# A change to a kernel

A Trainium2 kernel in raw Bass. Each change is traced through the code before it is run; then its result is given, and at the end why.

## The inputs

From the reference program:

~~~python
D_MODEL = 1024
BATCH = 1
SEQ = 1024
DEPTH = 1
N_MIXERS = 3
PLE_DIM = 256
EPS = 1e-6
ATTN_HEADS = 16
ATTN_KV_HEADS = 4
ATTN_HEAD_DIM = 64
WINDOW = 128
ATTN_BLOCK = 128
CONV_WIDTH = 31
SSM_EXPAND = 2
SSM_D_INNER = SSM_EXPAND * D_MODEL
SSM_HEAD_DIM = 64
SSM_HEADS = SSM_D_INNER // SSM_HEAD_DIM
SSM_GROUPS = 8
SSM_STATE = 128
SSM_CONV = 4
SSM_CHUNK = 128
MLP_HIDDEN = 4 * D_MODEL
kernel_name = "hybrid_swa_conformer_ssd_trunk"
~~~

The reference program's inputs, by name, type and shape:

~~~text
x: float32 [1, 1024, 1024]
p: float32 [1, 1, 1024, 256]
mix_norm_g: float32 [1, 1024]
mlp_norm_g: float32 [1, 1024]
ple_norm_g: float32 [1, 1024]
a_wqkv: float32 [1, 1024, 1536]
a_q_norm_g: float32 [1, 64]
a_k_norm_g: float32 [1, 64]
a_sinks: float32 [1, 16]
a_wo: float32 [1, 1024, 1024]
b_w_pw1: float32 [0, 1024, 2048]
b_b_pw1: float32 [0, 2048]
b_w_dw: float32 [0, 31, 1024]
b_b_dw: float32 [0, 1024]
b_ln_g: float32 [0, 1024]
b_ln_b: float32 [0, 1024]
b_w_pw2: float32 [0, 1024, 1024]
b_b_pw2: float32 [0, 1024]
c_w_in: float32 [0, 1024, 6176]
c_w_conv: float32 [0, 4, 4096]
c_b_conv: float32 [0, 4096]
c_dt_bias: float32 [0, 32]
c_A_log: float32 [0, 32]
c_D: float32 [0, 32]
c_norm_g: float32 [0, 2048]
c_w_out: float32 [0, 2048, 1024]
m_w1: float32 [1, 1024, 4096]
m_w2: float32 [1, 4096, 1024]
ple_w_proj: float32 [1, 256, 1024]
ple_w_gate: float32 [1, 1024, 1024]
~~~

## The kernel

This version passes the check below. Parts that the changes do not touch are left out, as marked.

~~~python
from contextlib import ExitStack
import concourse.bass as bass
from concourse import mybir
F32 = mybir.dt.float32
F32R = mybir.dt.float32r
U32 = mybir.dt.uint32
ALU = mybir.AluOpType
ACT = mybir.ActivationFunctionType
AX = mybir.AxisListType
P = 128
BANK = 512
EPS = 1e-6
WARM_UP = 26
HI, LO = 0, 1
# ... lines 15 to 30 left out
def trunk_layer(nc, x, x_first, x_turned, p_turned, mlp_g, ple_g, wqkv, sinks, wo, w1, w2, w_proj, w_gate, out):
    T, D = x.shape
    H = sinks.shape[0]
    HD = wo.shape[0] // H
    QKV = wqkv.shape[1]
    KV = (QKV // HD - H) // 2
    G = H // KV
    NB = T // P
    KT = D // P
# ... lines 40 to 53 left out
    with ExitStack() as ctx:
        def sem(name):
            return ctx.enter_context(nc.semaphore(name))
        def sb(name, shape, dt, where=ctx):
            return where.enter_context(nc.sbuf_tensor(name, shape, dt))
# ... lines 59 to 66 left out
        wo_raw = sb("wo_raw", [P, KT, D], F32)
# ... lines 68 to 72 left out
        gain = sb("gain", [P, D], F32)
# ... lines 74 to 82 left out
        NH = {"k": KV, "q0": H // 2, "q8": H // 2}
# ... lines 84 to 86 left out
        nmax = sb("nmax", [P, 2, G], F32)
        rmax = sb("rmax", [P, 2, G], F32)
        denom = sb("denom", [P, 2, G], F32)
        rden = sb("rden", [P, 2, G], F32)
        row_eps = sb("row_eps", [P, 1], F32)
        sb("to_line", [P, 48 + KT + 2], F32)
        in_a = ExitStack()
        xT = sb("xT", [P, 2, KT, P], F32R, in_a)
# ... lines 95 to 116 stand in the diff
        uT_f = sb("uT_f", [P, 2, KT, T], F32, first_uT)
        first_uT.close()
        uT = sb("uT", [P, 2, KT, T], F32R, in_b)
# ... lines 120 to 126 stand in the diff
        act_buf = sb("act_buf", [P, 2, BANK], F32, in_b)
        in_b.close()
        sig = act_buf
        xt = x_cols[:, 0:D].rearrange("p (k n) -> p k n", k=KT)
# ... lines 131 to 136 stand in the diff
        wo_s = WA[:].rearrange("p (s k n) -> p s k n", s=2, k=KT)
        w1_s = WB[:].rearrange("p (s k n) -> p s k n", s=2, k=KT)
        ORDER = (4, 5, 6, 7, 0, 1, 2, 3)
        g0_s = WA[:, 8192:16384].rearrange("p (s k n) -> p s k n", s=2, k=KT)
        free_uT = uT[:].rearrange("p s k n -> p (s k n)")
        free_uT_f = uT_f[:].rearrange("p s k n -> p (s k n)")
        u_late = WA[:, 0:8192].rearrange("p (s k n) -> p s k n", s=2, k=KT)
        wp_s = free_uT[:, 8192:12288].rearrange("p (s k n) -> p s k n", s=2, k=PT)
        eT = free_uT[:, 12288:16384].rearrange("p (s k n) -> p s k n", s=2, k=PT)
        u_raw = free_uT_f[:, 0:4096].rearrange("p (k n) -> p k n", k=KT)
# ... lines 147 to 259 left out
            return sum(1 for x in posts if x[0] <= j)
        pv_bank = ps[7]
        def proj_bank(X, b, par):
            if X == "q8" and isinstance(b, int) and b == 0:
# ... lines 264 to 269 stand in the diff
        gain_in = sem("gain_in")
        x_in = sem("x_in")
        row_moved = [sem(f"row_moved{i}") for i in range(8)]
# ... lines 273 to 284 left out
        wb_in = [sem(f"wb_in{k}") for k in range(KT)]
# ... lines 286 to 299 left out
        var_ready = {X: sem(f"{X}_var_ready") for X in PARTS}
        rstd_ready = {X: sem(f"{X}_rstd_ready") for X in PARTS}
        normed = {X: sem(f"{X}_normed") for X in PARTS}
# ... lines 303 to 309 stand in the diff
        v_hi = sem("v_hi")
        v_ready = sem("v_ready")
        scores_ready = sem("scores_ready")
        wrapped = sem("wrapped")
# ... lines 314 to 324 left out
        attended = sem("attended")
        oT_hi = sem("oT_hi")
# ... lines 327 to 378 left out
        def stand(eng, s, value):
            eng.wait_ge(s, value)
            if not isinstance(value, int):
                eng.sem_inc(passed, 1)
        def wait(eng, s, value):
            if not isinstance(value, int) or value > 0:
                eng.wait_ge(s, value)
# ... lines 386 to 418 left out
        def _(sp):
# ... lines 420 to 440 left out
            sp.dma_start(gain[:], mlp_g.partition_broadcast(P)).then_inc(gain_in, 16)
# ... lines 442 to 547 left out
            for n in range(R2, len(units)):
                load_unit(n)
                if units[n] == (7, 1):
# ... lines 551 to 555 left out
                    sp.dma_start(gain[:], ple_g.partition_broadcast(P)).then_inc(gain_in, 16)
# ... lines 557 to 584 left out
        def _(pool):
# ... lines 586 to 591 left out
            def row_norm(squares, var_sem, rstd_sem, b):
                stand(pool, squares, b + 1)
                pool.tensor_scalar(row_var[:], row_ssq[:], 1.0 / D, EPS, ALU.mult, ALU.add).then_inc(var_sem, 1)
                pool.wait_ge(var_sem, b + 1)
                pool.tensor_tensor(row_rstd[:], row_var[:], half[:, 0:1], ALU.pow).then_inc(rstd_sem, 1)
            def x_norm(b):
                stand(pool, x_squared, b + 1)
                pool.tensor_scalar(row_var[:], row_ssq[:], 1.0 / D, EPS, ALU.mult, ALU.add).then_inc(x_var, 1)
                pool.wait_ge(x_var, b + 1)
                pool.tensor_tensor(row_rstd[:], row_var[:], half[:, 0:1], ALU.pow).then_inc(x_rstd, 1)
                pool.tensor_scalar(row_eps[:], row_var[:], EPS, 1.0, ALU.mult, ALU.mult).then_inc(x_eps, 1)
                stand(pool, x_eps, b + 1)
            def scale_x(b):
                pool.wait_ge(xt_in, 16 * b + 16)
                pool.tensor_tensor(xt, xt, mix_col.unsqueeze(2).to_broadcast([P, KT, P]),
                                   ALU.mult).then_inc(x_scaled, 1)
            def head_norm(X, b):
                stand(pool, summed[X], b + 1)
                pool.tensor_scalar(var[X][:], ssq[X][:], 1.0 / HD, row_eps[:], ALU.mult, ALU.add).then_inc(var_ready[X], 1)
                pool.wait_ge(var_ready[X], b + 1)
                pool.tensor_tensor(rstd[X][:], var[X][:], half[:, 0:NH[X]], ALU.pow).then_inc(rstd_ready[X], 1)
            pool.memset(kT[:].bitcast(F32), 0.0).then_inc(zeros_ready, 1)
            pool.memset(vprev[:], 0.0).then_inc(zeros_ready, 1)
# ... lines 615 to 618 left out
            pool.iota(dist[:], pattern=[[-1, 2 * P]], base=P, channel_multiplier=1,
                      allow_small_or_imprecise_dtypes=True).then_inc(dist_step, 1)
            pool.wait_ge(dist_step, 1)
            pool.affine_select(out=dist[:], in_=dist[:], compare_op=ALU.is_ge, fill=0.0,
                               base=P, pattern=[[-1, 2 * P]], channel_multiplier=1).then_inc(dist_step, 1)
            pool.wait_ge(dist_step, 2)
            pool.affine_select(out=dist[:], in_=dist[:], compare_op=ALU.is_ge, fill=0.0,
                               base=-1, pattern=[[1, 2 * P]], channel_multiplier=-1).then_inc(dist_step, 1)
            pool.wait_ge(dist_step, 3)
            pool.tensor_tensor(dist[:, 0:P], dist[:, 0:P], dist[:, P:2 * P], ALU.add).then_inc(dist_step, 1)
            pool.wait_ge(dist_step, 4)
            pool.affine_select(out=dist[:, P:2 * P], in_=dist[:, P:2 * P], compare_op=ALU.is_ge, fill=-1e3 * MASKED,
                               base=0, pattern=[[-1, P]], channel_multiplier=1).then_inc(dist_step, 1)
            pool.wait_ge(dist_step, 5)
            def bias_of(h, cols, ready):
                slope = 2.0 ** (-8.0 * (h + 1) / H)
                pool.tensor_scalar(bias[:, h, :], dist[:, cols], -slope, 1.0, ALU.mult, ALU.mult).then_inc(ready, 1)
            for h in range(H):
                if h == 11:
                    x_norm(0)
                    head_norm("k", 0)
                if h == 14:
                    head_norm("q0", 0)
# ... lines 642 to 651 stand in the diff
                    stand(pool, pv_done, 4 * b)
                copy(vz[:, 0, HI, :], vprev[:]).then_inc(dv_moved, 1)
            def keep_v(b):
                stand(pool, v_ready, 2 * b + 2)
                copy(vprev[:], vnext[:]).then_inc(dv_moved, 1)
            def mask_probs(t):
                stand(pool, pT_hi, t + 1)
                pool.affine_select(out=pT[:, HI, 0, :], in_=pT[:, HI, 1, :].bitcast(F32), compare_op=ALU.is_gt, fill=0.0,
                                   base=0, pattern=[[0, G], [-1, P]], channel_multiplier=1).then_inc(pT_masked, 1)
                stand(pool, pT_ready, t + 1)
                pool.affine_select(out=pT[:, LO, 0, :], in_=pT[:, LO, 1, :].bitcast(F32), compare_op=ALU.is_gt, fill=0.0,
                                   base=0, pattern=[[0, G], [-1, P]], channel_multiplier=1).then_inc(pT_masked, 1)
            def place_sinks(n, j):
                t, i = 4 * n + j, j % 2
                if not isinstance(t, int) or t >= 2:
                    stand(pool, exps_done, t - 1)
                pool.tensor_scalar(probs[:, i, :, P], sink[:, G * j:G * j + G], 1.0, 1.0, ALU.mult,
                                   ALU.mult).then_inc(sink_placed, 1)
            def body(n, last=False):
                head_norm("q8", n)
                place_sinks(n, 1)
                mask_probs(4 * n - 1)
                if not last:
                    x_norm(n + 1)
                    if not (isinstance(n, int) and n == NB - 2):
                        scale_x(n + 2)
                place_sinks(n, 2)
                dv_hi_part(n)
                mask_probs(4 * n)
                if not last:
                    head_norm("q0", n + 1)
                    keep_v(n)
                place_sinks(n, 3)
                if not last:
# ... lines 686 to 692 stand in the diff
            pool.wait_ge(consts_in, 16)
            place_sinks(0, 0)
# ... lines 695 to 702 stand in the diff
                if j == 0:
                    place_sinks(0, 2)
                if j == 1:
                    x_norm(1)
# ... lines 707 to 711 left out
                    keep_v(0)
                if j == 2:
                    head_norm("k", 1)
                    mask_probs(1)
# ... lines 716 to 724 stand in the diff
                row_norm(h_squared, h_var, h_rstd, b)
            with pool.Fori(NB, 2 * NB) as b:
                row_norm(h_squared, h_var, h_rstd, b)
        @block.scalar
        def _(act):
            def hi_unit(u, kind, k, free=()):
                for s, v in free:
                    wait(act, s, v)
# ... lines 733 to 738 left out
                dst = split_to(kind, k, HI)
                nc.scalar.activation(dst, shaped(raw, dst), ACT.Copy).then_inc(w_hi, 1)
# ... lines 741 to 744 left out
            def x_squares(b):
                act.wait_ge(x_in, 16 * (b + 1))
                wait(act, x_rstd, b)
# ... lines 748 to 757 left out
            def part_squares(X, b, par):
# ... lines 759 to 770 left out
                cols = NH[X] * HD
                nc.scalar.activation(kn[:, 0:cols], proj_bank(X, b, par)[:, 0:cols], ACT.Square).then_inc(squared[X], 1)
            def stage_v(b, par):
                act.wait_ge(projected["k"], b + 1)
                wait(act, v_ready, 2 * b)
                wait(act, dv_moved, 2 * b)
                act.wait_ge(x_rstd, b + 1)
                nc.scalar.activation(vnext[:], proj_bank("k", b, par)[:, KV * HD:2 * KV * HD], ACT.Copy,
                                     scale=row_rstd[:]).then_inc(v_staged, 1)
            def v_hi_part(b):
                act.wait_ge(v_staged, b + 1)
                wait(act, pv_done, 4 * b)
                nc.scalar.activation(vz[:, 1, HI, :], vnext[:], ACT.Copy).then_inc(v_hi, 1)
            def k_hi_part(b, par):
# ... lines 785 to 792 stand in the diff
                wait(act, scores_ready, 8 * b + (-4 if X == "q0" else 0))
                rows = q_rows(odd, HI)
                nc.scalar.activation(qT[rows, q_heads(X, odd), :], turn_bank[rows, :].rearrange("p (a n) -> p a n", a=G),
                                     ACT.Copy, scale=gq_s[rows, :]).then_inc(T_hi[X], 1)
            def exps(n, j):
# ... lines 798 to 800 left out
                for r in range(G):
                    row = probs[:, i, r, 0:P + 1]
# ... lines 803 to 805 left out
            def pT_hi_part(t, odd):
                act.wait_ge(probs_turned, t + 1)
                wait(act, pv_done, t)
                nc.scalar.activation(pT[:, HI, 1, :], pT_bank[odd][:], ACT.Copy).then_inc(pT_hi, 1)
            def attention_out(n, j):
# ... lines 811 to 813 left out
                mine = slice(HD * (j % 2), HD * (j % 2 + 1))
                flat = RES[:].rearrange("p b n -> p (b n)")
                for odd in range(2):
                    moved = nc.scalar.activation(flat[odd * HD:(odd + 1) * HD, bass.ds(n * D + j * 2 * P, 2 * P)],
# ... lines 818 to 843 left out
            def body(n, par, first=False, last=False):
                for j in range(GROUPS):
                    t = 4 * n + j
                    if last:
                        last_part(n, j)
                        continue
                    before_last = isinstance(n, int) and n == NB - 2
                    if j == 0:
                        part_squares("q8", n, par)
                    if j == 1:
                        q_hi_part("q8", n, 0)
                        q_hi_part("q8", n, 1)
                    if j == 2 and not before_last:
                        xT_hi_part(n + 2, par)
                    if j == 3:
                        q_hi_part("q0", n + 1, 0)
                        q_hi_part("q0", n + 1, 1)
                        k_hi_part(n + 1, 1 - par)
                    exps(n, j)
                    if j == 1:
                        part_squares("q0", n + 1, 1 - par)
                    if j == 2:
                        part_squares("k", n + 1, 1 - par)
                        stage_v(n + 1, 1 - par)
                    if j == 3 and before_last:
                        wo_hi_unit(0)
                        part_squares("q8", NB - 1, 1 - par)
                    if not (first and j < 1):
                        pT_hi_part(t - 1, (j - 1) % 2)
                    if not (first and j < 2):
                        attention_out(*before(n, j, 2))
                    if j == 0:
                        x_squares(n + 1)
                    if j == 1:
                        v_hi_part(n)
                    if before_last and j == 1:
                        oT_hi_half(0, 0)
                        oT_hi_half(0, 1)
# ... lines 882 to 915 left out
            q_hi_part("q0", 0, 0)
            q_hi_part("q0", 0, 1)
            hi_unit(11, "q8", 3)
# ... lines 919 to 928 stand in the diff
            oT_hi_half(1, 1)
            oT_hi_half(2, 0)
            attention_out(NB - 1, GROUPS - 1)
            oT_hi_half(2, 1)
            def h_squares(b, summed_sem, base, bb):
                act.wait_ge(attended, NB * GROUPS)
                wait(act, uT_done, 2 * bb)
                stand(act, summed_sem, base + 2 * b + 2)
# ... lines 937 to 952 left out
            for k in range(2):
                hi_unit(U_W1 + k, "w1", k, [(wo_lo, KT)])
            step(2, False)
            with act.Fori(0, (NB - 4) // 2) as i:
# ... lines 957 to 1090 left out
            def gate(q):
# ... lines 1092 to 1097 left out
                if c in (0, 3):
                    wait(act, out_ready, q - 1)
# ... lines 1100 to 1197 left out
        def _(dve):
            def lo_unit(u, kind, k):
                raw = ring[:, k % 2, :]
                dst, top = split_to(kind, k, LO), split_to(kind, k, HI)
# ... lines 1202 to 1204 left out
                nc.vector.tensor_tensor(dst, shaped(raw, dst), top.bitcast(F32), ALU.subtract).then_inc(w_split, 1)
            def xT_lo_part(b, par):
                dve.wait_ge(xT_hi, b + 2)
                nc.vector.tensor_tensor(xT_of[par][LO], xt, xT_of[par][HI].bitcast(F32),
                                        ALU.subtract).then_inc(xT_ready, 1)
            def first_scale(hf):
                dve.wait_ge(xt_in, 16)
                nc.vector.tensor_tensor(xt[:, 4 * hf:4 * hf + 4, :], xt[:, 4 * hf:4 * hf + 4, :],
                                        mix_col[:, 4 * hf:4 * hf + 4].unsqueeze(2).to_broadcast([P, 4, P]),
                                        ALU.mult).then_inc(x_scaled, 1)
            def first_xT_lo(hf):
                dve.wait_ge(xT_hi, hf + 1)
                nc.vector.tensor_tensor(xT[:, LO, 4 * hf:4 * hf + 4, :], xt[:, 4 * hf:4 * hf + 4, :],
                                        xT[:, HI, 4 * hf:4 * hf + 4, :].bitcast(F32),
                                        ALU.subtract).then_inc(xT_ready, 1)
            def head_sums(X, b):
                dve.wait_ge(squared[X], b + 1)
                cols = NH[X] * HD
                nc.vector.tensor_reduce(ssq[X][:], kn[:, 0:cols].rearrange("p (h d) -> p h d", d=HD), AX.X,
                                        ALU.add).then_inc(summed[X], 1)
            def head_scale(X, b, par):
# ... lines 1226 to 1228 left out
                cols = NH[X] * HD
                if X != "k":
                    wait(dve, turned[X], b)
                    nc.vector.tensor_tensor(
                        heads[X].rearrange("p (h d) -> p h d", d=HD),
                        proj_bank(X, b, par)[:, 0:cols].rearrange("p (h d) -> p h d", d=HD),
                        rstd[X][:].unsqueeze(2).to_broadcast([P, NH[X], HD]), ALU.mult).then_inc(normed[X], 1)
                    return
                nc.vector.tensor_tensor(
                    heads[X].rearrange("p (h a d) -> p h a d", a=2, d=HD),
                    proj_bank(X, b, par)[:, 0:cols].rearrange("p (h d) -> p h d", d=HD).unsqueeze(2)
                    .to_broadcast([P, NH[X], 2, HD]),
                    rstd[X][:].unsqueeze(2).unsqueeze(3).to_broadcast([P, NH[X], 2, HD]), ALU.mult
                ).then_inc(normed[X], 1)
# ... lines 1243 to 1250 stand in the diff
                dve.wait_ge(T_hi[X], 2 * b + (1 + odd))
                nc.vector.scalar_tensor_tensor(
                    out=qT[low, q_heads(X, odd), :], in0=turn_bank[high, :].rearrange("p (a n) -> p a n", a=G),
                    scalar=gq_s[high, :], in1=qT[high, q_heads(X, odd), :].bitcast(F32), op0=ALU.mult,
                    op1=ALU.subtract).then_inc(T_ready[X], 1)
            def v_diff(b):
# ... lines 1257 to 1259 left out
                wait(dve, dv_moved, 2 * b)
                nc.vector.tensor_tensor(vprev[:], vprev[:], vnext[:], ALU.subtract).then_inc(v_diffed, 1)
            def v_lo_part(b):
                dve.wait_ge(v_hi, b + 1)
                nc.vector.tensor_tensor(vz[:, 1, LO, :], vnext[:], vz[:, 1, HI, :].bitcast(F32),
                                        ALU.subtract).then_inc(v_ready, 1)
                dve.wait_ge(dv_moved, 2 * b + 1)
                nc.vector.tensor_tensor(vz[:, 0, LO, :], vprev[:], vz[:, 0, HI, :].bitcast(F32),
# ... lines 1268 to 1280 stand in the diff
                            dve.wait_ge(bias_first, G * (j + 1))
                        else:
                            dve.wait_ge(bias_full, G * (j + 1))
                        wait(dve, probs_turned, t - 1)
# ... lines 1285 to 1291 stand in the diff
                                               in1=nsink[:, G * j:G * j + G], op0=ALU.mult,
                                               op1=ALU.min).then_inc(nmax_ready, 1)
            def invert(n, j):
# ... lines 1295 to 1297 left out
            def scale_probs(n, j):
                t, i = 4 * n + j, j % 2
                dve.wait_ge(rden_ready, t + 1)
                nc.vector.tensor_tensor(probs[:, i, :, 0:P], probs[:, i, :, 0:P],
                                        rden[:, i, :].unsqueeze(2).to_broadcast([P, G, P]),
                                        ALU.mult).then_inc(probs_ready, 1)
            def pT_lo_part(t, odd):
                dve.wait_ge(pT_hi, t + 1)
                nc.vector.tensor_tensor(pT[:, LO, 1, :], pT_bank[odd][:], pT[:, HI, 1, :].bitcast(F32),
# ... lines 1307 to 1337 left out
            def body(n, par, first=False, last=False):
                for j in range(GROUPS):
                    t = 4 * n + j
                    if last:
                        last_part(n, j)
                        continue
                    before_last = isinstance(n, int) and n == NB - 2
                    if j == 3:
                        head_scale("k", n + 1, 1 - par)
                    add_bias(n, j, first)
                    if j == 0:
                        head_sums("q8", n)
                    if j == 1:
                        q_lo_part("q8", n, 0)
                        q_lo_part("q8", n, 1)
                    if j == 2:
                        head_scale("q0", n + 1, 1 - par)
                        if before_last:
                            oT_lo_half(0, 0)
                            oT_lo_half(0, 1)
                        else:
                            xT_lo_part(n + 2, par)
                    if j == 3:
                        q_lo_part("q0", n + 1, 0)
                        q_lo_part("q0", n + 1, 1)
                        k_lo_part(n + 1, 1 - par)
                    if j == 2:
                        head_sums("k", n + 1)
                    invert(n, j)
                    scale_probs(n, j)
                    if j == 0:
                        head_scale("q8", n, par)
                    if j == 1:
                        head_sums("q0", n + 1)
                    if j == 3 and before_last:
                        wo_lo_unit(0)
                        head_sums("q8", NB - 1)
                    if not (first and j < 1):
                        pT_lo_part(t - 1, (j - 1) % 2)
                    if j == 0:
                        v_diff(n)
                    if j == 1:
                        v_lo_part(n)
            flat = RES[:].rearrange("p b n -> p (b n)")
            def wo_lo_unit(k):
                dve.wait_ge(wo_hi, k + 1)
                nc.vector.tensor_tensor(wo_s[:, LO, k, :], wo_raw[:, k, :], wo_s[:, HI, k, :].bitcast(F32),
                                        ALU.subtract).then_inc(wo_lo, 1)
            def oT_lo_half(b, hf):
                dve.wait_ge(oT_hi, 2 * b + (hf + 1))
                nc.vector.tensor_tensor(oT[:, hf, LO, :], flat[:, bass.ds(b * D + hf * BANK, BANK)],
                                        oT[:, hf, HI, :].bitcast(F32), ALU.subtract).then_inc(oT_ready, 1)
            dve.wait_ge(xt_in, 16)
            nc.vector.tensor_scalar(gq_s[:], gq_col, HD ** -0.5, None, ALU.mult).then_inc(gq_ready, 1)
# ... lines 1392 to 1413 left out
            lo_unit(11, "q8", 3)
            dve.wait_ge(consts_in, 16)
            nc.vector.tensor_scalar(nsink[:], sink[:], -1.0, None, ALU.mult)
# ... lines 1417 to 1426 stand in the diff
            def add_attention(b, odd):
                dve.wait_ge(wo_half, half_done(b, 1))
                dve.wait_ge(xr_in, 16 * b + 16)
# ... lines 1430 to 1433 left out
            def h_norm(b, bb, gains):
                dve.wait_ge(gain_in, 16 * gains)
                dve.wait_ge(h_rstd, bb + 1)
                nc.vector.scalar_tensor_tensor(out=hn[:], in0=flat[:, bass.ds(b * D, D)], scalar=row_rstd[:],
                                               in1=gain[:], op0=ALU.mult, op1=ALU.mult).then_inc(hn_ready, 1)
            def uT_lo_part(b, bb, banks):
                for hf in range(2):
                    dve.wait_ge(uT_hi, 2 * bb + (hf + 1))
                    nc.vector.tensor_tensor(uT[:, LO, 4 * hf:4 * hf + 4, bass.ds(b * P, P)],
# ... lines 1443 to 1460 left out
            with dve.Fori(0, (NB - 4) // 2) as i:
# ... lines 1462 to 1466 left out
            def square(i):
                dve.wait_ge(z_relu, i + 1)
                nc.vector.tensor_tensor(z_of(i), ps[i % 4][:], z_of(i), ALU.mult).then_inc(z_squared, 1)
# ... lines 1470 to 1475 left out
            def t1_second():
                dve.wait_ge(t_step, 1)
                nc.vector.tensor_tensor(tsum[T1], tsum[T1], u(LO, 0, 1), ALU.add).then_inc(t_step, 1)
            def t1_third():
                dve.wait_ge(t_step, 2)
                nc.vector.tensor_tensor(tsum[T1], tsum[T1], u(LO, 0, 0), ALU.subtract).then_inc(t_sum, 1)
# ... lines 1482 to 1484 left out
            def t2_second():
                dve.wait_ge(t_step, 3)
                nc.vector.tensor_tensor(tsum[T2], tsum[T2], u(LO, 1, 1), ALU.add).then_inc(t_sum, 1)
# ... lines 1488 to 1490 left out
            def t3_second():
                dve.wait_ge(t_step, 5)
                nc.vector.tensor_tensor(tsum[T3], tsum[T3], u(LO, 0, 0), ALU.subtract).then_inc(t_sum, 1)
# ... lines 1494 to 1496 left out
            def t4_second():
                dve.wait_ge(t_step, 5)
                nc.vector.tensor_tensor(tsum[T4], tsum[T4], u(LO, 1, 0), ALU.add).then_inc(t_sum, 1)
# ... lines 1500 to 1503 left out
            def a_sum_part(g, i):
                if i not in (1, 2, 3, 4):
                    return
                dst = a_source(g, i)
# ... lines 1508 to 1534 left out
            def join_chains(q):
# ... lines 1536 to 1542 left out
                if name == "z21":
                    dve.wait_ge(z_clipped, g)
                    nc.vector.tensor_tensor(buf, y[:], buf, ALU.mult).then_inc(zq_ready, 1)
# ... lines 1546 to 1553 left out
            def square_joined(q):
# ... lines 1555 to 1560 left out
                nc.vector.scalar_tensor_tensor(out=buf, in0=buf, scalar=0.0, in1=buf, op0=ALU.max,
                                               op1=ALU.mult).then_inc(zq_ready, 1)
# ... lines 1563 to 1710 left out
            def add_gated(s):
# ... lines 1712 to 1714 left out
                if s == NB * NC - 1:
                    for i, (at, half_cols) in enumerate(last_pieces):
                        dve.wait_ge(proj_done, s + 1 + i)
                        nc.vector.tensor_tensor(sig[:, s % 2, half_cols], ps[at][:, half_cols], sig[:, s % 2, half_cols],
                                                ALU.mult).then_inc(gated, 1)
# ... lines 1720 to 1732 left out
                nc.vector.tensor_tensor(there, proj, there, ALU.mult).then_inc(gated, 1)
# ... lines 1734 to 1830 left out
        def _(pe):
            def project_first(X, *parts):
                w, at = {"k": (wq_kv, 0), "q0": (wq_q, 0), "q8": (wq_q, BANK)}[X]
                for m, unit_k in parts:
# ... lines 1835 to 1841 left out
                    for kt in (2 * unit_k, 2 * unit_k + 1):
                        for s in (HI, LO) if m == HI else (HI,):
                            mm = nc.tensor.matmul(proj_bank(X, 0, 0)[:], xT[:, s, kt, :], w[:, m, kt, at:at + BANK],
                                                  start=(m == HI and kt == 0 and s == HI), stop=(m == LO and kt == KT - 1))
                if parts[-1] == (LO, KT // 2 - 1):
                    mm.then_inc(projected[X], 1)
            def project(X, b, par, kts=range(KT)):
# ... lines 1849 to 1857 left out
                for kt in kts:
                    for i, (s, m) in enumerate(PASSES):
                        mm = nc.tensor.matmul(proj_bank(X, b, par)[:], xT_of[par][s][:, kt, :], w[:, m, kt, at:at + BANK],
                                              start=(kt == 0 and i == 0), stop=(kt == KT - 1 and i == 2))
                if kts[-1] == KT - 1:
                    mm.then_inc(projected[X], 1)
            def turn_k(b, par):
                pe.wait_ge(normed["k"], b + 1)
                for v in range(KV):
                    mm = nc.tensor.transpose(proj_bank("k", b, par)[:, v * P:(v + 1) * P], kn[:, v * P:(v + 1) * P], ident[:])
                mm.then_inc(turned["k"], 1)
            def turn_q(X, b):
# ... lines 1870 to 1872 left out
                else:
                    wait(pe, T_ready["q8"], 2 * b)
                for a in range(4):
                    mm = nc.tensor.transpose(turn_bank[:, a * P:(a + 1) * P],
                                             heads[X][:, a * P:(a + 1) * P], ident[:])
                mm.then_inc(turned[X], 1)
            def scores(n, j):
                t = 4 * n + j
# ... lines 1881 to 1890 stand in the diff
            def turn_probs(n, j):
                t = 4 * n + j
                pe.wait_ge(probs_ready, t + 1)
                wait(pe, pT_ready, t - 1)
                for r in range(G):
                    mm = nc.tensor.transpose(pT_bank[j % 2][:, pos(r) * P:(pos(r) + 1) * P],
                                             probs[:, j % 2, r, 0:P], ident[:])
                mm.then_inc(probs_turned, 1)
            def weigh_values(n, j):
# ... lines 1900 to 1902 left out
                wait(pe, attended, t)
                done = 0
                for kt in (1, 0):
# ... lines 1906 to 1908 left out
                    for s, m in PASSES:
                        at = 2 * HD * (j // 2)
                        mm = nc.tensor.matmul(pv_bank[:], vz[:, kt, s, at:at + 2 * HD], pT[:, m, kt, :],
                                              start=(done == 0), stop=(done == 5))
                        done += 1
                mm.then_inc(pv_done, 1)
            def before(n, j, lag):
                return (n, j - lag) if j >= lag else (n - 1, j - lag + GROUPS)
            def body(n, par, first=False, last=False):
                for j in range(GROUPS):
                    scores(n, j)
                    if j == 0 and last:
                        project_out(0, False, ks=range(0, 1), cs=range(0, 1))
                    if j == 0 and not last:
                        if first:
                            project_first("q8", (HI, 3), (LO, 2), (LO, 3))
                        else:
                            project("q8", n, par, kts=Q8_TAIL)
                        project("q0", n + 1, 1 - par, kts=range(0, 4))
                    if j == 1:
                        if not last:
                            project("q0", n + 1, 1 - par, kts=range(4, KT))
                        turn_q("q8", n)
                        if not last:
                            project("k", n + 1, 1 - par, kts=range(0, 2))
                    if j == 2 and not last:
                        project("k", n + 1, 1 - par, kts=range(2, KT))
                    if j == 3 and not last:
                        turn_q("q0", n + 1)
                        project("q8", n + 1, 1 - par, kts=range(0, 4))
                        turn_k(n + 1, 1 - par)
                        project("q8", n + 1, 1 - par, kts=range(4, Q8_TAIL[0]))
                        if isinstance(n, int) and n == NB - 2:
                            project("q8", n + 1, 1 - par, kts=Q8_TAIL)
                    if last and j == 1:
                        project_out(0, False, ks=range(0, 1), cs=range(1, NC))
                        project_out(0, False, ks=range(1, 2))
                    if last and j == 3:
                        project_out(1, True, ks=range(0, 4), cs=range(0, 1))
                    if not (first and j < 2):
                        weigh_values(*before(n, j, 2))
                    if last and j == 2:
                        project_out(0, False, ks=range(2, 4))
                    if not (first and j < 1):
                        turn_probs(*before(n, j, 1))
            def project_out(b, odd, ks=range(KT), cs=range(NC)):
# ... lines 1955 to 1963 left out
                wait(pe, h_added, 2 * b - 2)
                for k in ks:
# ... lines 1966 to 1970 left out
                    for c in cs:
                        for i, (s, m) in enumerate(PASSES):
                            mm = nc.tensor.matmul(out_bank(b, odd, c)[:], oT[:, hf, s, k % 4 * P:(k % 4 + 1) * P],
                                                  wo_s[:, m, k, c * BANK:(c + 1) * BANK],
                                                  start=(k == 0 and i == 0), stop=(k == KT - 1 and i == 2))
                    if k % 4 == 3 and NC - 1 in cs:
                        mm.then_inc(wo_half, 1)
# ... lines 1978 to 1982 left out
            project_first("k", (HI, 0), (HI, 1), (LO, 0), (HI, 2), (LO, 1), (HI, 3), (LO, 2), (LO, 3))
            project_first("q0", (HI, 0), (HI, 1), (LO, 0), (LO, 1), (HI, 2), (HI, 3), (LO, 2), (LO, 3))
            turn_k(0, 0)
            project_first("q8", (HI, 0), (HI, 1), (LO, 0), (HI, 2), (LO, 1))
# ... lines 1987 to 1996 stand in the diff
            turn_probs(NB - 1, GROUPS - 1)
            project_out(0, False, ks=range(4, KT))
            weigh_values(NB - 1, GROUPS - 1)
            project_out(1, True, ks=range(4, KT))
            def turn_h(b, bb, banks):
# ... lines 2002 to 2005 left out
                wait(pe, uT_ready, 2 * bb - 2)
                for hf in range(2):
                    for k in range(4):
                        kt = 4 * hf + k
                        mm = nc.tensor.transpose(banks[hf][:, k * P:(k + 1) * P], hn[:, kt * P:(kt + 1) * P], ident[:])
                    mm.then_inc(uT_done, 1)
# ... lines 2012 to 2016 left out
            with pe.Fori(0, (NB - 4) // 2) as i:
                step(2 * i + 4, False)
                step(2 * i + 5, True)
            for i in range(2 * MT):
# ... lines 2021 to 2029 left out
                wait(pe, z_squared, i - 3)
                for kt in range(KT):
                    for q, (s, r) in enumerate(PASSES):
                        mm = nc.tensor.matmul(ps[i % 4][:], w1_s[:, s, kt, m * P:(m + 1) * P],
                                              uT[:, r, kt, th * BANK:(th + 1) * BANK],
                                              start=(kt == 0 and q == 0), stop=(kt == KT - 1 and q == 2))
                mm.then_inc(z_ready, 1)
# ... lines 2037 to 2044 left out
            def product(q):
# ... lines 2046 to 2049 left out
                if i == 0:
# ... lines 2051 to 2054 left out
                    wait(pe, zq_ready, 4 * (g - 2))
                if i in (1, 5) and g == 1:
                    pe.wait_ge(z_squared, 8)
                if i == 1:
                    wait(pe, z_added, 3 * (g - 2) + (2 if g == 2 else 1))
                if i in (2, 4) or (i == 3 and g > 1):
                    pe.wait_ge(z_copied, copied_by(g, {2: "z11", 3: "z22", 4: "z12"}[i]))
                if i == 5:
                    wait(pe, z_added, 3 * (g - 2) + 3)
# ... lines 2064 to 2067 left out
                for m in range(2):
                    for k in range(4):
                        for n, (s, r) in enumerate(PASSES):
                            mm = nc.tensor.matmul(chain[:, m, :], a_slot[q % 4][:, s, k, m * P:(m + 1) * P],
                                                  right(i)(r)[:, k, :], start=(opens and k == 0 and n == 0),
                                                  stop=(closes and k == 3 and n == 2), skip_group_check=True)
                mm.then_inc(prod_done, 1)
            for q in range(NP):
                product(q)
            def contract(t):
# ... lines 2078 to 2084 left out
                for m in range(4):
                    for k in range(2):
                        for n, (s, r) in enumerate(PASSES):
                            mm = nc.tensor.matmul(ps[4 * (j % 2) + m][:], operand(t, 0, s)[:, k, m * P:(m + 1) * P],
                                                  operand(t, 1, r)[:, k, :], start=(g == 0 and k == 0 and n == 0),
                                                  stop=(g == NG - 1 and k == 1 and n == 2), skip_group_check=True)
                mm.then_inc(step_done, 1)
            def turn_d(i):
# ... lines 2093 to 2102 left out
                for hf in range(2):
                    for k in range(4):
                        kt = 4 * hf + k
                        mm = nc.tensor.transpose(d_banks(i)[hf][:, k * P:(k + 1) * P], hn[:, kt * P:(kt + 1) * P], ident[:])
                    mm.then_inc(uT_done, 1)
# ... lines 2108 to 2111 left out
            def gate(name, m, ks=range(4)):
# ... lines 2113 to 2124 left out
                for k in ks:
                    for q, (u, r) in enumerate(PASSES):
                        mm = nc.tensor.matmul(ps[at][:], gate_operand(left, u)[:, k, m * P:(m + 1) * P],
# ... lines 2128 to 2130 left out
                if ks[-1] == 3:
                    mm.then_inc(gate_done, 1)
            def embed(s):
# ... lines 2134 to 2147 left out
                for at, cols in last_pieces if s == NB * NC - 1 else ((ps.index(embed_bank(s)), slice(0, BANK)),):
                    if s == NB * NC - 1 and at != 7:
                        pe.wait_ge(gated, s)
                    for k in range(PT):
                        for q, (u, m) in enumerate(PASSES):
                            mm = nc.tensor.matmul(ps[at][:, cols], eT[:, u, k, b * P:(b + 1) * P],
                                                  wp_s[:, m, k, c * BANK + cols.start:c * BANK + cols.stop],
                                                  start=(k == 0 and q == 0), stop=(k == PT - 1 and q == 2))
                    mm.then_inc(proj_done, 1)
# ... lines 2157 to 2212 left out
~~~

## The check

Each version is built for the chip and then run in the instruction-level simulator with its race detector on. The run must end, and the outputs must be finite and agree with the reference within bounds. A version can fail by a data race, a semaphore race, a deadlock, NaN or inf, wrong values, a read of memory that it has not written, or a refusal by the build. The simulator fills memory that was never written with NaN and refuses most reads of bytes that still belong to an earlier tile. The race detector takes semaphore waits and drains, with what follows from them, as order. Queue order serves between TensorE's matmuls and transposes, except in the row-tile case below; on another engine it does not order a compute instruction's write after an earlier compute instruction's read, whatever the distance. It also counts as data races, when nothing orders them, two engines on one PSUM bank and 32-partition quadrant, reads included; two matmuls from different row tiles of one tiling mode into one bank and quadrant; and two Pool instructions in which different Q7 cores both read or both write the same 16 partitions, the cores being counted from each operand's start partition. A wait on an engine's compute instruction covers its earlier compute instructions. Most reads of SBUF or PSUM bytes last written under another tensor's name are refused, padding included.

## Change 1, to the kernel above

~~~diff
--- before.py
+++ after.py
@@ -95,22 +95,21 @@
         kn = sb("kn", [P, 2 * KV * HD], F32, in_a)
         qn = sb("qn", [P, H * HD], F32, in_a)
         qT = sb("qT", [P, H, P], F32R, in_a)
-        kT = sb("kT", [P, 2, KV, 2, P], F32R, in_a)
+        kT = sb("kT", [P, 2, KV, 3, P], F32R, in_a)
         vnext = sb("vnext", [P, KV * HD], F32, in_a)
         vz = sb("vz", [P, 2, 2, KV * HD], F32R, in_a)
         x_cols = sb("x_cols", [P, D + KT + 2], F32, in_a)
-        sb("after_values", [P, KV * HD - KT - 2], F32, in_a)
+        sb("after_values", [P, 54], F32, in_a)
         pT = sb("pT", [P, 2, 2, BANK], F32R, in_a)
         probs = sb("probs", [P, 2, G, P + 2], F32, in_a)
-        vprev = sb("vprev", [P, KV * HD], F32, in_a)
         current = sb("current", [P, P], F32, in_a)
-        sb("after_probs", [P, 640], F32, in_a)
         bias = sb("bias", [P, H, P], F32, in_a)
+        sb("after_bias", [P, 48], F32, in_a)
         xT1_lo = sb("xT1_lo", [P, KT, P], F32R, in_a)
         xT1_hi = sb("xT1_hi", [P, KT, P], F32R, in_a)
-        dist = sb("dist", [P, 2 * P], F32, in_a)
         xn = sb("xn", [P, D], F32, in_a)
         xb = sb("xb", [P, D], F32, in_a)
+        vprev = sb("vprev", [P, KV * HD], F32, in_a)
         in_a.close()
         in_b = ExitStack()
         first_uT = ExitStack()
@@ -120,7 +119,6 @@
         hn = sb("hn", [P, D], F32, in_b)
         only_b = ExitStack()
         xr = sb("xr", [P, D], F32, only_b)
-        sb("gap", [P, P // 2], F32, only_b)
         oT = sb("oT", [P, 2, 2, BANK], F32R, only_b)
         only_b.close()
         emb = sb("emb", [P, NB, PT * P], F32, in_b)
@@ -131,6 +129,7 @@
         columns = x_cols[:, D:D + KT + 2]
         mix_col, gq_col, gk_col = columns[:, 0:KT], columns[:, KT:KT + 1], columns[:, KT + 1:KT + 2]
         xT_of = ((xT[:, HI], xT[:, LO]), (xT1_hi[:], xT1_lo[:]))
+        dist = gain[:, 0:2 * P]
         heads = {"k": kn[:], "q0": qn[:, 0:H // 2 * HD], "q8": qn[:, H // 2 * HD:H * HD]}
         wq_q = WA[:].rearrange("p (s k n) -> p s k n", s=2, k=KT)
         wq_kv = WB[:].rearrange("p (s k n) -> p s k n", s=2, k=KT)
@@ -264,6 +263,10 @@
                 return ps[7]
             return ps[1 - par] if X == "k" else ps[par]
         score_bank = (ps[2], ps[3])
+        def key_slots(n):
+            return sorted(((n - 1) % 3, n % 3))
+        def before_and_now(n):
+            return (0, 1) if (n - 1) % 3 < n % 3 else (1, 0)
         score_keys = [bank.rearrange("p (h a n) -> p h a n", h=2, a=2) for bank in score_bank]
         pT_bank = (ps[4], ps[5])
         consts_in = sem("consts_in")
@@ -303,7 +306,6 @@
         turned = {X: sem(f"{X}_turned") for X in PARTS}
         T_hi = {X: sem(f"{X}_T_hi") for X in PARTS}
         T_ready = {X: sem(f"{X}_T_ready") for X in PARTS}
-        k_shifted = sem("k_shifted")
         v_staged = sem("v_staged")
         v_diffed = sem("v_diffed")
         dv_moved = sem("dv_moved")
@@ -642,10 +644,6 @@
                 bias_of(h, slice(P, 2 * P), bias_first)
             def copy(to, what):
                 return pool.tensor_scalar(to, what.bitcast(F32), 1.0, 1.0, ALU.mult, ALU.mult)
-            def shift_k(b):
-                stand(pool, scores_ready, 8 * b)
-                copy(kT[:, :, :, 0, :].rearrange("p s v n -> p (s v) n"),
-                     kT[:, :, :, 1, :].rearrange("p s v n -> p (s v) n")).then_inc(k_shifted, 1)
             def dv_hi_part(b):
                 stand(pool, v_diffed, b + 1)
                 if not (isinstance(b, int) and b == 0):
@@ -686,7 +684,6 @@
                     head_norm("k", n + 1)
                 mask_probs(4 * n + 1)
                 if not last:
-                    shift_k(n + 1)
                     place_sinks(n + 1, 0)
                 mask_probs(4 * n + 2)
             scale_x(1)
@@ -695,8 +692,6 @@
             place_sinks(0, 1)
             head_norm("q8", 0)
             for j in range(GROUPS):
-                if j == 3:
-                    shift_k(1)
                 pool.wait_ge(biased, G * (j + 1))
                 for r in range(G):
                     bias_of(G * j + r, slice(0, P), bias_full)
@@ -716,9 +711,8 @@
                 if j == 3:
                     mask_probs(2)
             place_sinks(1, 0)
-            with pool.Fori(1, NB - 2) as n:
+            for n in range(1, NB - 1):
                 body(n)
-            body(NB - 2)
             body(NB - 1, last=True)
             mask_probs(NB * GROUPS - 1)
             with pool.Fori(0, NB) as b:
@@ -785,8 +779,8 @@
                 act.wait_ge(turned["k"], b + 1)
                 if isinstance(b, int) and b == 0:
                     act.wait_ge(zeros_ready, 1)
-                wait(act, k_shifted, b)
-                nc.scalar.activation(kT[:, HI, :, 1, :], proj_bank("k", b, par)[:].rearrange("p (a n) -> p a n", a=KV),
+                wait(act, scores_ready, 8 * (b - 1))
+                nc.scalar.activation(kT[:, HI, :, b % 3, :], proj_bank("k", b, par)[:].rearrange("p (a n) -> p a n", a=KV),
                                      ACT.Copy, scale=gk_col).then_inc(T_hi["k"], 1)
             def q_hi_part(X, b, odd):
                 act.wait_ge(turned[X], b + 1)
@@ -919,10 +913,8 @@
             xT_hi_part(1, 1)
             body(0, 0, first=True)
             body(1, 1)
-            with act.Fori(0, (NB - 4) // 2) as m:
-                body(2 * m + 2, 0)
-                body(2 * m + 3, 1)
-            body(NB - 2, 0)
+            for n in range(2, NB - 1):
+                body(n, n % 2)
             body(NB - 1, 1, last=True)
             attention_out(NB - 1, GROUPS - 2)
             pT_hi_part(NB * GROUPS - 1, 1)
@@ -1243,8 +1235,8 @@
             def k_lo_part(b, par):
                 dve.wait_ge(T_hi["k"], b + 1)
                 nc.vector.scalar_tensor_tensor(
-                    out=kT[:, LO, :, 1, :], in0=proj_bank("k", b, par)[:].rearrange("p (a n) -> p a n", a=KV),
-                    scalar=gk_col, in1=kT[:, HI, :, 1, :].bitcast(F32), op0=ALU.mult,
+                    out=kT[:, LO, :, b % 3, :], in0=proj_bank("k", b, par)[:].rearrange("p (a n) -> p a n", a=KV),
+                    scalar=gk_col, in1=kT[:, HI, :, b % 3, :].bitcast(F32), op0=ALU.mult,
                     op1=ALU.subtract).then_inc(T_ready["k"], 1)
             def q_lo_part(X, b, odd):
                 high, low = q_rows(odd, HI), q_rows(odd, LO)
@@ -1268,13 +1260,14 @@
                                         ALU.subtract).then_inc(v_ready, 1)
             def add_bias(n, j, first):
                 t, i = 4 * n + j, j % 2
+                then, now = before_and_now(n)
                 if first:
                     dve.wait_ge(current_ready, 2)
                 for half_bank in range(2):
                     stand(dve, scores_ready, 2 * t + (1 + half_bank))
-                    nc.vector.copy_predicated(score_keys[half_bank][:, :, 0, :],
+                    nc.vector.copy_predicated(score_keys[half_bank][:, :, then, :],
                                               current[:].bitcast(U32).unsqueeze(1).to_broadcast([P, 2, P]),
-                                              score_keys[half_bank][:, :, 1, :]).then_inc(wrapped, 1)
+                                              score_keys[half_bank][:, :, now, :]).then_inc(wrapped, 1)
                 for r in range(G):
                     if r == 0:
                         if first:
@@ -1285,7 +1278,7 @@
                     if r % 2 == 0:
                         stand(dve, wrapped, 2 * t + (1 + r // 2))
                     nc.vector.tensor_tensor_reduce(
-                        probs[:, i, r, 0:P], score_keys[r // 2][:, r % 2, 0, :],
+                        probs[:, i, r, 0:P], score_keys[r // 2][:, r % 2, then, :],
                         bias[:, G * j + r, :], 1.0, 0.0, ALU.add, ALU.max, rmax[:, i, r:r + 1]).then_inc(biased, 1)
                 dve.wait_ge(biased, 4 * t + 4)
                 nc.vector.scalar_tensor_tensor(out=nmax[:, i, :], in0=rmax[:, i, :], scalar=-1.0,
@@ -1417,10 +1410,8 @@
             xT_lo_part(1, 1)
             body(0, 0, first=True)
             body(1, 1)
-            with dve.Fori(0, (NB - 4) // 2) as m:
-                body(2 * m + 2, 0)
-                body(2 * m + 3, 1)
-            body(NB - 2, 0)
+            for n in range(2, NB - 1):
+                body(n, n % 2)
             body(NB - 1, 1, last=True)
             pT_lo_part(NB * GROUPS - 1, 1)
             oT_lo_half(1, 1)
@@ -1881,10 +1872,11 @@
                 pe.wait_ge(T_ready["q0" if j < 2 else "q8"], 2 * n + 2)
                 pe.wait_ge(T_ready["k"], n + 1)
                 wait(pe, biased, 4 * t)
+                a, b = key_slots(n)
                 for r in range(G):
-                    dst = score_bank[r // 2][:, (r % 2) * 2 * P:(r % 2 + 1) * 2 * P]
+                    dst = score_keys[r // 2][:, r % 2, :, :]
                     for m in (HI, LO):
-                        mm = nc.tensor.matmul(dst, qT[:, G * j + r, :], kT[:, m, j, :, :].rearrange("p a n -> p (a n)"),
+                        mm = nc.tensor.matmul(dst, qT[:, G * j + r, :], kT[:, m, j, a:b + 1:b - a, :],
                                               start=(m == HI), stop=(m == LO))
                     if r % 2 == 1:
                         mm.then_inc(scores_ready, 1)
@@ -1987,10 +1979,8 @@
             turn_q("q0", 0)
             body(0, 0, first=True)
             body(1, 1)
-            with pe.Fori(0, (NB - 4) // 2) as m:
-                body(2 * m + 2, 0)
-                body(2 * m + 3, 1)
-            body(NB - 2, 0)
+            for n in range(2, NB - 1):
+                body(n, n % 2)
             body(NB - 1, 1, last=True)
             project_out(1, True, ks=range(0, 4), cs=range(1, NC))
             weigh_values(NB - 1, GROUPS - 2)
~~~

### Trace

1. Hunks, in order.
- Buffers: `kT` gets 3 slots per head. `after_values` shrinks to 54. `vprev` moves to the end. `after_probs` and the `dist` tensor go, and `after_bias` (48) comes.
- In `in_b`, `gap` goes. `dist` becomes `gain[:, 0:2 * P]`.
- `key_slots` and `before_and_now` are added.
- `k_shifted` and `shift_k` go, with both calls.
- The Pool, scalar, vector and tensor block loops become Python loops.
- `k_hi_part` waits on `scores_ready` and writes slot `b % 3`. `k_lo_part` writes the same slot.
- `add_bias` indexes `then`/`now`. `scores` reads a stepped slice of `kT`.

2. Layout, in fp32 elements from the start of `in_a`, taking declared sizes (KV = 4, KT = 8, H = 16, NB = 8).
- After the change: xT 0–2048, kn to 2560, qn to 3584, qT to 5632, kT (3072) to 8704, vnext to 8960, vz to 9984.
- Then x_cols (1034) to 11018, pad 54 to 11072, pT to 13120, probs (1040) to 14160, current to 14288, bias to 16336, pad 48 to 16384.
- Then xT1_lo to 17408, xT1_hi to 18432, xn to 19456, xb to 20480, vprev to 20736.
- The old end was 20752, so the total shrinks by 16. Rounding of odd sizes is not printed and could move these by a few elements.

3. Overlay by `in_b`: uT 0–16384, hn 16384–17408 on `xT1_lo`, xr 17408–18432 on `xT1_hi`, oT 18432–20480 on `xn` and `xb`. Is any early write newly exposed?
- `oT[:, 0]` falls on `xn` and `oT[:, 1]` on `xb`. In the old layout oT was 18496–20544, over dist, `xn` and `xb`, so both were already overlaid.
- `oT_hi_half(0, 0)` runs in `body(6)` at j = 1, after `x_squares(7)` at j = 0, as before.
- xr covered parts of both `xT1` buffers before; now it covers only `xT1_hi`.
- `vprev` now lies past the end of oT. No printed early writer gains a new victim here.

4. Slots of `kT`, run by hand.
- n = 0: (-1) % 3 = 2 and 0 give slots (0, 2), slice `0:3:2`. `before_and_now` gives (1, 0), so the past block is output half 1 (slot 2) and the current one is half 0.
- n = 1: slots (0, 1), slice `0:2:1`, (0, 1). n = 2: slots (1, 2), slice `1:3:1`, (0, 1).
- n = 3: slots (0, 2), (1, 0). n = 7: slots 0 and 1, (0, 1).
- Each time `then` is the position of slot (n-1) % 3.

5. Does n = 0 read slot 2 unwritten? `pool.memset(kT[:].bitcast(F32), 0.0).then_inc(zeros_ready, 1)` covers all three slots. `k_hi_part(0)` waits for `zeros_ready`, and `scores` waits for `T_ready["k"]`, which follows from it. The past block is zero, as in the old slot 0.

6. When may a slot be overwritten? Block b replaces block b-3, last read by `scores(b-2, 3)`.
- `scores_ready` rises 2 per group, 8 per block, so block b-2 is complete at 8(b-1). That is exactly the new wait.
- b = 2: wait 8, and slot 2 was last read by block 0. b = 4: wait 24, and slot 1 was last read by block 2. b = 7: wait 48, and slot 1 was last read by block 5.
- b = 0 and b = 1 give -8 and 0, which `wait` skips. Slot 1 has had no reader by then, and the memset was awaited at b = 0.
- `k_lo_part` waits for `T_hi["k"]`, so it inherits the order for the low half.

7. Can that wait hang? `k_hi_part(n + 1)` in `body(n)` asks for 8n, the scores of block n-1. The tensor queue issues those before anything `turned["k"]` needs at n + 1. No cycle arises.

8. What did the removed waits also carry? `shift_k` gave Pool `scores_ready`, and `k_shifted` gave the scalar engine Pool's earlier work.
- `place_sinks(n+1, 0)` has its own `exps_done` wait, value 4n + 3, which covers the exps of t = 4n + 2 on the same half of `probs`.
- `mask_probs` stands on `pT_hi`, whose producer waited `pv_done`, so rewriting `pT[..., 0, :]` follows its reads.
- `pT_hi_part` waits `pv_done` itself. `stage_v` waits `dv_moved` and `x_rstd`.
- Pool's `row_eps` rewrite follows `head_norm("q8", n)`, which awaited its read through `var_ready`. Each printed use keeps a direct wait.

9. Loops. The old scalar, vector and tensor trips were 2, 3, 4, 5 and then 6 with par 0. `range(2, 7)` with `n % 2` gives the same pairs. Pool ran 1–5 and then 6; now it runs 1–6. The `n == NB - 2` branches fire only at 6, as before. Integer values make `stand` skip `sem_inc(passed, 1)`; no wait on `passed` is printed. Every caller now supplies Python integers for `b % 3`.

10. Operand legality.
- The matmul's moving operand is [P, 2, 128] with a slot step of 128 or 256 elements. The output is [P, 2, 128], 256 fp32 in one bank. The Trainium skill limits one matmul output to a 2 KiB bank, and this is half.
- Partitions still come from dim 0.
- `copy_predicated` keeps shape [P, 2, P] and only swaps halves. The reduction reads the half just merged, after `wrapped`.

11. `dist` on `gain`: who else writes those bytes?
- `sp.dma_start(gain[:], mlp_g.partition_broadcast(P))` does. Pool writes `dist` with iota and reads it up to the `bias_full` instructions of block 0.
- If that DMA were issued before those reads were done, it would be a data race, since the Trainium skill orders a DMA only by waits on the issuing engine before it.
- The SP lines before the DMA, which decide when it is issued, are left out. The printed lines neither show a missing order nor prove one.
- The old kernel needed no wait for Pool here, so the order would have to come from attention-phase loads standing before it in SP's queue.
- `ple_g` comes later still. `h_norm` waits for `gain_in`, and both views carry the name `gain`, so no foreign-name read results.

12. Weighing. The slot ring, its waits, the output halves, the loop ranges and the overlay all agree in numbers, and no printed line shows a fault. The riskiest new access is `dist` in `gain`, whose order against the `mlp_g` load stays unproved; a failure there would be a data race. For the slot ring the closing line is `wait(act, scores_ready, 8 * (b - 1))`. The forecast is a pass, with that load as the main doubt.

Verdict before the run: it passes the check (chance of passing: 62 in 100).

### Result

The version failed with a data race.

~~~text
RaceCondition: Single-core race (core 0)
READ(xT1_hi) without proper synchronization with prior op WRITE(oT) which is Activation instruction #279, but this READ is only synchronized with Activation instructions through #269.
Prior Instruction I-1812 : ACT Activation wait:S[attended]>=4 out=[dt.float32r@oT_set:[[2048, 128], [1, 512]]] in=[dt.float32@RES_set:[[8192, 128], [1, 512]], 0, 1, 0] func=ActivationFunctionType.Copy  update:S[oT_hi]++1
Current Instruction I-6834 :  PE Matmult out=[dt.float32@pair0_set:[[1024, 128], [1, 512]]] in=[dt.float32r@WB_set+3584:[[8192, 128], [1, 512]], dt.float32r@xT1_hi_set+896:[[1024, 128], [1, 128]]] start_tensor_calc=False stop_tensor_calc=False tile_size=(128, 128) tile_position=(0, 0) 
~~~

## Trying a fix

The matmul is `project("k", 7, 1, ...)`, issued in `body(6)` at j = 2: weight offset 3584 is 7 * 512 and `xT1_hi` offset 896 is 7 * 128, so kt = 7. The earlier write is `oT_hi_half(0, 0)` at j = 1. Steps 2 and 3 put the end of `xT1_hi` and the start of `oT` both at 18432, using declared sizes. SBUF sizes are padded to 32 bytes, eight fp32: `x_cols` 1034 takes 1040 and `after_values` 54 takes 56, so `xT1_hi` ends at 18440. `oT`, with `gap` removed, starts at 18432: eight columns of kt = 7 are shared. Rounded, `x_cols` and `after_values` are to total 1088, so `after_values` gets 48. That also realigns `xn`, `xb` and `vprev`; a new gap would only move `oT`. The other printed in_a and in_b sizes are multiples of eight.

~~~diff
--- before.py
+++ after.py
@@ -100,5 +100,5 @@
         vz = sb("vz", [P, 2, 2, KV * HD], F32R, in_a)
         x_cols = sb("x_cols", [P, D + KT + 2], F32, in_a)
-        sb("after_values", [P, 54], F32, in_a)
+        sb("after_values", [P, 48], F32, in_a)
         pT = sb("pT", [P, 2, 2, BANK], F32R, in_a)
         probs = sb("probs", [P, 2, G, P + 2], F32, in_a)
~~~

With 1040 + 48 = 1088, `pT` starts at 11072, `xT1_hi` ends at 18432 where `oT` begins, and `vprev` starts at 20480 where `oT` ends. The total shrinks by eight, so space is no risk. Padding to 64 bytes gives the same placements; a coarser padding would not. The order of `dist` in `gain` against the `mlp_g` load remains the main fault that could still show, since the SP lines before it are left out. Chance of passing: 83 in 100.

The patched version passed the check.

The run confirms that six declared columns fewer of pad, eight after 32-byte rounding, end the reported race; it was not run on a chip. The patch cures the fault: the buffers no longer share bytes, and no wait, overlap or part of the change is given up. The 32-byte unit is inferred, since 64-byte rounding fits too. A small gap before `oT` could also serve, but that, like each hunk alone, is untested.

## Why change 1 failed

Two buffers whose lifetimes overlap may touch but not share bytes, unless waits or other order that counts put the one buffer's write of those bytes after the last read of what the other holds there. Nothing orders the projection's read against the early `oT` write; before the change, the 64 columns of `gap` kept them apart by addresses alone. A chip could be harmed: the bytes are shared and still live, and the Trainium skill's overview calls unsynchronised access to the same memory a real hazard.

The trace in hindsight. Step 3 went wrong, on ground that step 2 had left open. Step 2 placed tensors at declared sizes, said rounding "could move these by a few elements", and left it there. Step 3 then relied on a clearance of zero and concluded that "No printed early writer gains a new victim here", which is false. With 32-byte rounding its placements are off too: `oT[:, 0]` starts on the last eight columns of `xT1_hi`, and `xr` also covers the last eight columns of `xT1_lo`, so "now it covers only `xT1_hi`" is false.

With zero clearance a few elements decide the case. The printed sizes 1034 and 54 (4136 and 216 bytes) are not multiples of 32, and the check's text mentions padding.

By declared sizes the old `xT1_hi` ended at 18448 and `oT` began at 18496: 48 elements apart, or 40 with 32-byte rounding. Step 3 checked the early `oT_hi_half(0, 0)` only against `xn` and `xb`, not against `xT1_hi`, which the projections of block 7 still read.

Step 12 repeated the error when it said that the overlay agrees "in numbers" and that no printed line shows a fault. Steps 11 and 12 made `dist` in `gain` the main doubt. The patched version leaves it unchanged, and the check passed.

To carry over. When a change repacks overlaid SBUF tensors, add up the layout with each odd-sized tensor rounded as the allocator rounds it. Where two lifetimes then meet at one address, check the early writer against the neighbour that is still in use.
